# A change to a kernel

A Trainium2 kernel in Tile. Each change is traced through the code before it is run; then its result is given, and at the end why.

## The inputs

From the reference program:

~~~python
D_MODEL = 2048
BATCH = 1
SEQ = 256
DEPTH = 2
MEM_LEN = 256
A_WIDTH = D_MODEL // 2
B_WIDTH = D_MODEL - A_WIDTH
DIFF_HEAD_DIM = 64
DIFF_HEADS = B_WIDTH // (2 * DIFF_HEAD_DIM)
CONF_KERNEL = 31
SHORT_KERNEL = 3
C_WIDTH = D_MODEL
X_HEADS = 4
X_HEAD_DIM = D_MODEL // X_HEADS
D_FF = 4 * D_MODEL
Q_BLOCK = 128
EPS = 1e-6
N_EVEN = (DEPTH + 1) // 2
N_ODD = DEPTH // 2
EVEN_IN = 2 * A_WIDTH + 3 * B_WIDTH
ODD_IN = 3 * C_WIDTH
kernel_name = "hybrid_conformer_diffattn_shortconv_trunk"
_drawn_inputs = setup_inputs
def setup_inputs(seed: int = 0) -> dict:
    key = jax.random.key(seed)
    ks = iter(jax.random.split(key, 32))
    f32 = jnp.float32
    def dense(shape):
        return jax.random.normal(next(ks), shape, f32) * (shape[-2] ** -0.5)
    def gain(shape):
        return 1.0 + 0.02 * jax.random.normal(next(ks), shape, f32)
    def small(shape, scale=0.02):
        return scale * jax.random.normal(next(ks), shape, f32)
    return {
        "x": jax.random.normal(next(ks), (BATCH, SEQ, D_MODEL), f32),
        "mem": jax.random.normal(next(ks), (BATCH, MEM_LEN, D_MODEL), f32),
        "mem_norm_g": gain((D_MODEL,)),
        "final_norm_g": gain((D_MODEL,)),
        "mix_norm_g": gain((DEPTH, D_MODEL)),
        "xattn_norm_g": gain((DEPTH, D_MODEL)),
        "mlp_norm_g": gain((DEPTH, D_MODEL)),
        "even_w_in": dense((N_EVEN, D_MODEL, EVEN_IN)),
        "conv_a_w": jax.random.normal(next(ks), (N_EVEN, CONF_KERNEL, A_WIDTH), f32) * (CONF_KERNEL ** -0.5),
        "conv_a_b": small((N_EVEN, A_WIDTH)),
        "ln_a_g": gain((N_EVEN, A_WIDTH)),
        "ln_a_b": small((N_EVEN, A_WIDTH)),
        "lambda_q1": small((N_EVEN, DIFF_HEAD_DIM), 0.1),
        "lambda_k1": small((N_EVEN, DIFF_HEAD_DIM), 0.1),
        "lambda_q2": small((N_EVEN, DIFF_HEAD_DIM), 0.1),
        "lambda_k2": small((N_EVEN, DIFF_HEAD_DIM), 0.1),
        "subln_g": gain((N_EVEN, 2 * DIFF_HEAD_DIM)),
        "even_w_out": dense((N_EVEN, D_MODEL, D_MODEL)),
        "odd_w_in": dense((N_ODD, D_MODEL, ODD_IN)),
        "conv_c_w": jax.random.normal(next(ks), (N_ODD, SHORT_KERNEL, C_WIDTH), f32) * (SHORT_KERNEL ** -0.5),
        "odd_w_out": dense((N_ODD, C_WIDTH, D_MODEL)),
        "xq_w": dense((DEPTH, D_MODEL, D_MODEL)),
        "xk_w": dense((DEPTH, D_MODEL, D_MODEL)),
        "xv_w": dense((DEPTH, D_MODEL, D_MODEL)),
        "xo_w": dense((DEPTH, D_MODEL, D_MODEL)),
        "mlp_w1": dense((DEPTH, D_MODEL, D_FF)),
        "mlp_w2": dense((DEPTH, D_FF, D_MODEL)),
    }
def setup_inputs(seed=0):
    import zlib
    import numpy as np
    out = dict(_drawn_inputs(seed))
    spreads = {}
    factors = {'mem_norm_g': 8.0,
     'final_norm_g': 8.64,
     'xattn_norm_g': 8.0,
     'ln_a_g': 5.048,
     'ln_a_b': 5.844,
     'lambda_q2': 8.0,
     'subln_g': 4.264,
     'mlp_norm_g': 3.345}
    for name, (base, spread) in spreads.items():
        noise = np.random.default_rng([zlib.crc32(name.encode()), seed]).standard_normal(out[name].shape)
        drawn = base * np.exp(spread * noise) if base else spread * noise
        out[name] = __import__('jax').numpy.asarray(drawn.astype(out[name].dtype))
    for name, factor in factors.items():
        out[name] = (out[name] * factor).astype(out[name].dtype)
    return out
~~~

## The kernel

This version passes the check below. Parts that the changes do not touch are left out, as marked.

~~~python
from contextlib import ExitStack
import numpy as np
import concourse.bass as bass
import concourse.tile as tile
from concourse import mybir
from concourse.masks import make_identity
from concourse._compat import with_exitstack
F32 = mybir.dt.float32
F32R = mybir.dt.float32r
I32 = mybir.dt.int32
AF = mybir.ActivationFunctionType
ALU = mybir.AluOpType
AX = mybir.AxisListType
P = 128
D = 2048
S = 256
NC = D // P
AW = 1024
NA = AW // P
H1 = 8
XH = 4
EPS = 1e-6
LAM0 = 0.2
NEG = -3.0e38
CK = 31
VEC = {}
# ... lines 27 to 34 left out
NV = _n
NG = VEC["conv_a_b"]
@with_exitstack
def trunk(ctx: ExitStack, tc: tile.TileContext, d):
    nc = tc.nc
    T, G = nc.tensor, nc.gpsimd
    inorder = [False]
    class Engine:
        def __init__(self, engine, token):
            self.engine, self.token = engine, token
        def __getattr__(self, name):
            def call(*a, **k):
                i = getattr(self.engine, name)(*a, **k)
                if inorder[0]:
                    tc.stamp_issue_order_token(i.ins, self.token)
                return i
            return call
    V, A = Engine(nc.vector, "dve"), Engine(nc.scalar, "act")
    head = ctx.enter_context(tc.tile_pool(name="head", bufs=1))
    xpool = ctx.enter_context(tc.tile_pool(name="xpool", bufs=1))
    half = ctx.enter_context(tc.tile_pool(name="half", bufs=13))
    wraw = ctx.enter_context(tc.tile_pool(name="wraw", bufs=4))
    wspl = ctx.enter_context(tc.tile_pool(name="wspl", bufs=3))
    tmp = ctx.enter_context(tc.tile_pool(name="tmp", bufs=2))
    const = ctx.enter_context(tc.tile_pool(name="const", bufs=1))
    small = ctx.enter_context(tc.tile_pool(name="small", bufs=4))
    gvec = head.tile([P, NG], F32, name="gvec")
    mrbc = head.tile([P, S], F32, name="mrbc")
    head.tile([P, 480 - NG - S], F32, name="rest")
    brow = small.tile([P, 2], F32, name="brow", bufs=1)
    small.tile([P, 88], F32, name="even", bufs=1)
    pools = {}
    BUFS = {"att": {"t32": 7, "rb": 3, "sq": 2}, "mlp": {"t32": 2, "rb": 1}}
    def scratch(tag, name, shape=(P, S)):
        return pools[pools["now"]].tile(list(shape), F32, tag=tag, name=name, bufs=BUFS[pools["now"]][tag])
    ps_mm = ctx.enter_context(tc.tile_pool(name="ps_mm", bufs=4, space=bass.MemoryType.PSUM))
    ps_at = ctx.enter_context(tc.tile_pool(name="ps_at", bufs=3, space=bass.MemoryType.PSUM))
    ps_nm = ctx.enter_context(tc.tile_pool(name="ps_nm", bufs=1, space=bass.MemoryType.PSUM))
    def f(ap):
        return ap.bitcast(F32)
    x = xpool.tile([P, NC, S], F32, name="x")
    nc.sync.dma_start(out=gvec, in_=d["vec"][:, :NG])
    vec = const.tile([P, NV - NG], F32, name="vec")
    ident = const.tile([P, P], F32, name="ident")
    make_identity(nc, ident)
    onec = {}
    for n in (2048, 1024, 128):
        onec[n] = const.tile([P, 1], F32, name=f"onec{n}")
        G.memset(onec[n], 1.0 / n)
    idle = half.tile([P, 512], F32R, tag="half", name="idle")
    V.memset(f(idle), 0.0)
    rest = ps_nm.tile([P, 512], F32, tag="nm", name="rest")
    for _ in range(11):
        T.matmul(rest, idle[:, :P], idle, start=True, stop=True)
    zero = small.tile([P, 1], F32, name="zero", bufs=1)
    V.memset(zero, 0.0)
    A.copy(zero, zero)
    def col(name, c=0):
        i = VEC[name] + c
        return gvec[:, i:i + 1] if i < NG else vec[:, i - NG:i - NG + 1]
    neglam = const.tile([P, 1], F32, name="neglam")
    subg = const.tile([P, 1], F32, name="subg")
    def load_vec():
        nc.sync.dma_start(out=vec, in_=d["vec"][:, NG:])
        lv = vec[:, VEC["lam"] - NG:VEC["lam"] - NG + 256].rearrange("p (a b) -> p a b", a=4)
        lp = scratch("t32", "lp")[:, :128].rearrange("p (a b) -> p a b", a=2)
        V.tensor_tensor(lp, lv[:, 0:4:2], lv[:, 1:4:2], op=ALU.mult)
        ls = small.tile([P, 2], F32, name="ls", bufs=1)
        V.reduce_sum(out=ls, in_=lp, axis=AX.X)
        le = small.tile([P, 2], F32, name="le", bufs=1)
        A.activation(le, ls, AF.Exp)
        V.tensor_tensor(neglam, le[:, 1:2], le[:, 0:1], op=ALU.subtract)
        V.tensor_scalar(neglam, neglam, -LAM0, None, op0=ALU.add)
        V.tensor_scalar(subg, col("subln_g"), 1.0 - LAM0, None, op0=ALU.mult)
    GRP = 2
# ... lines 110 to 112 left out
    END = 1 << 30
    background, stages = [], []
    rate, calls, strict = [0], [0], [False]
    def ordered(i, token):
        tc.stamp_issue_order_token(i.ins, token)
    def later(fn, lag=4):
        background.append((calls[0] + lag, fn))
    def stage(delay, fn):
        stages.append((calls[0] + delay, fn))
    def run_later(n, upto):
        while n and background and background[0][0] <= upto:
            background.pop(0)[1]()
            n -= 1
    def run_stages(upto):
        while True:
            due = [e for e in stages if e[0] <= upto]
            if not due:
                return
            stages.remove(due[0])
            due[0][1]()
    def mm(*a, **k):
        i = T.matmul(*a, **k)
        if strict[0]:
            ordered(i, "pe")
    def transpose(**k):
        i = T.transpose(**k)
        if strict[0]:
            ordered(i, "pe")
    def weights(src):
# ... lines 142 to 144 left out
        raw = wraw.tile([P, 1024], F32, tag="raw", name="raw")
        hi = wspl.tile([P, 1024], F32R, tag="whi", name="whi")
        lo = wspl.tile([P, 1024], F32R, tag="wlo", name="wlo", bufs=4)
# ... lines 148 to 153 left out
        return hi, lo
    def wide_piece(ps, hi, lo, act, k, first, last):
        w = [slice(j * P, (j + 1) * P) for j in range(8)]
        for j in range(7 if last else 8):
            mm(ps, hi[:, w[j]], act.both(k + j), start=first and j == 0, stop=False)
        for j in range(8):
            mm(ps[:, :S], lo[:, w[j]], act.hi(k + j), start=False, stop=False)
        if last:
            mm(ps, hi[:, w[7]], act.both(k + 7), start=False, stop=True)
    def proj_group(srcs, act, order=(0, 1)):
        pp = [ps_mm.tile([P, 512], F32, tag="mm", name="mm") for _ in srcs]
        for g in order:
            if g == order[-1] and len(srcs) > 1:
                run_stages(END)
            for src, ps in zip(srcs, pp):
                hi, lo = weights(src[:, g * 1024:(g + 1) * 1024])
                first, last = g == order[0], g == order[-1]
                wide_piece(ps, hi, lo, act, g * 8, first, last)
        return pp
    def long_run(ps, h, l, act):
        w = [slice(j * P, (j + 1) * P) for j in range(8)]
        for k in range(15):
            mm(ps, h[k // 8][:, w[k % 8]], act.both(k), start=k == 0, stop=False)
        for k in range(16):
            mm(ps[:, :S], l[k // 8][:, w[k % 8]], act.hi(k), start=False, stop=False)
        mm(ps, h[1][:, w[7]], act.both(15), start=False, stop=True)
        return ps
    def proj_long(src, act):
        ps = ps_mm.tile([P, 512], F32, tag="mm", name="mm")
        h, l = zip(*[weights(src[:, g * 1024:(g + 1) * 1024]) for g in range(2)])
        return long_run(ps, h, l, act)
    def proj(src, act):
        return proj_group([src], act)[0]
    def summed(ps):
        t = tmp32("sum")
        A.copy(t, ps[:, S:])
        V.tensor_tensor(t, ps[:, :S], t, op=ALU.add)
        return t
    def proj_rows(src, xh, xl, before=None):
        pp = [ps_mm.tile([P, 512], F32, tag="mm", name="mmr") for _ in range(2)]
# ... lines 194 to 205 left out
    class Act:
        def __init__(self, nch, name):
            self.t = [half.tile([P, 4, 2, S], F32R, tag="half", name=name) for _ in range(nch // 4)]
        def hi(self, k):
            return self.t[k // 4][:, k % 4, 0]
        def lo(self, k):
            return self.t[k // 4][:, k % 4, 1]
        def both(self, k):
            return self.t[k // 4][:, k % 4].rearrange("p a s -> p (a s)")
        def put(self, k, src):
            A.copy(self.hi(k), src)
            V.tensor_tensor(self.lo(k), src, f(self.hi(k)), op=ALU.subtract)
        def put2(self, k, src):
            t, src = self.t[k // 4][:, k % 4:k % 4 + 2], src.rearrange("p (a s) -> p a s", a=2)
            A.copy(t[:, :, 0], src)
            V.tensor_tensor(t[:, :, 1], src, f(t[:, :, 0]), op=ALU.subtract)
        def put_scaled(self, k, src, g):
            A.activation(self.hi(k), src, AF.Copy, scale=g)
            V.scalar_tensor_tensor(self.lo(k), src, g, f(self.hi(k)), op0=ALU.mult, op1=ALU.subtract)
    def joined(*acts):
        a = Act(0, "")
        a.t = [t for b in acts for t in b.t]
        return a
    def mean_rows(acc, n, pool=None, tag="nm"):
        ps = (pool or ps_nm).tile([P, 512], F32, tag=tag, name="nmr")
        for t in range(2):
            mm(ps[:, t:t + 1], acc[:, t * P:(t + 1) * P], onec[n], start=True, stop=True)
        return ps[:, 0:2]
    def spread(rows):
        ps = ps_nm.tile([P, 512], F32, tag="nm", name="nmb")[:, :S]
        for t in range(2):
            transpose(out=ps[:, t * P:(t + 1) * P], in_=rows[:, t:t + 1].broadcast_to([P, P]), identity=ident)
        return ps
    def rstd_rows(acc, n, pool=None, name="rrow", rows=None, late=None):
        v = small.tile([P, 2], F32, tag="rs_v", name="rs_v")
        V.tensor_scalar(v, mean_rows(acc, n), EPS, None, op0=ALU.add)
        if rows is not None:
            V.scalar_tensor_tensor(v, rows, 1.0 / n, v, op0=ALU.mult, op1=ALU.add)
        if late is not None:
            V.tensor_tensor(v, mean_rows(late, n, ps_mm, "mm"), v, op=ALU.add)
        return rsqrt(v, 2, pool, name)
    def rsqrt(v, w, pool=None, name="rrow"):
        y = (pool or small).tile([P, w], F32, tag=f"{name}{w}", name=name, bufs=4 if w == 2 and not pool else 1)
        V.tensor_scalar(y.bitcast(I32), v.bitcast(I32), -0.5, float(0x5F3759DF), op0=ALU.mult, op1=ALU.add)
        V.tensor_scalar(v, v, -0.5, None, op0=ALU.mult)
        t = small.tile([P, w], F32, tag=f"rs_t{w}", name="rs_t", bufs=2 if w == 2 else 1)
        for _ in range(3):
            V.tensor_tensor(t, y, y, op=ALU.mult)
            V.tensor_tensor(t, t, v, op=ALU.mult)
            V.scalar_tensor_tensor(y, t, 1.5, y, op0=ALU.add, op1=ALU.mult)
        return y
    def to_sbuf(ps, pool=None, name="rb"):
        r = pool.tile([P, S], F32, tag=name, name=name) if pool else scratch("rb", name)
        A.copy(r, ps)
        return r
    def rstd(acc, n, rows=None):
        return to_sbuf(spread(rstd_rows(acc, n, rows=rows)))
    class SumSq:
        def __init__(self):
            self.acc = tmp.tile([P, S], F32, tag="accsq", name="accsq")
            self.first, self.rows = True, None
        def add(self, src):
            if self.first:
                A.activation(self.acc, src, AF.Square)
                self.first = False
                return
            sq = scratch("sq" if pools["now"] == "att" else "t32", "sq")
            A.activation(sq, src, AF.Square)
            V.tensor_tensor(self.acc, self.acc, sq, op=ALU.add)
    def tmp32(name="t32"):
        return scratch("t32", name)
    def residual(k, ps, nxt, ss, gname):
        for i in range(2):
            V.tensor_tensor(x[:, k], x[:, k], ps[:, i * S:(i + 1) * S], op=ALU.add)
        if nxt is not None:
            nxt.put_scaled(k, x[:, k], col(gname, k))
        if ss is not None:
            ss.add(x[:, k])
        if gname == "final_norm_g" and ss is not None:
            A.activation(x[:, k], x[:, k], AF.Copy, scale=col(gname, k))
    def softmax_rows(src, width, scale):
        mx = small.tile([P, 1], F32, tag="mx", name="mx")
        V.reduce_max(out=mx, in_=src, axis=AX.X)
        nm = small.tile([P, 1], F32, tag="nmx", name="nmx")
        V.tensor_scalar(nm, mx, -scale, None, op0=ALU.mult)
        return softmax_from(src, nm, width, scale)
    def softmax_from(src, bias, width, scale):
        p = pools["att"].tile([P, S], F32, tag="pexp", name="pexp", bufs=4)
        sm = small.tile([P, 1], F32, tag="psum", name="psum")
        A.activation(p[:, :width], src, AF.Exp, bias=bias, scale=scale, accum_out=sm)
        inv = small.tile([P, 1], F32, tag="pinv", name="pinv")
        V.reciprocal(inv, sm)
        return p, inv
    mem_r = {}
    def even_mixer():
        xa, ss = Act(NC, "xn"), SumSq()
        w = d["even_in"]
        mask = pools["att"].tile([P, 2, P], F32, name="mask", bufs=1)
        G.memset(mask, 0.0)
        G.affine_select(out=mask[:, 1], in_=mask[:, 1], compare_op=ALU.is_ge, fill=-NEG, base=0,
                        pattern=[[-1, P]], channel_multiplier=1)
        def load_x(g):
            nc.sync.dma_start(out=x[:, 2 * g:2 * g + 2], in_=d["xT"][:, 2 * g:2 * g + 2])
            for k in (2 * g, 2 * g + 1):
                xa.put_scaled(k, x[:, k], col("mix0", k))
                stage(4, lambda k=k: ss.add(x[:, k]))
            if g == 7:
                stage(6, x_rows)
        rr = {}
        def x_rows():
            rr["col"] = rstd_rows(ss.acc, D, const, "rcol")
            stage(2, x_spread)
        def x_spread():
            rr["bc"] = to_sbuf(spread(rr["col"]))
        vh = half.tile([P, 2, AW], F32R, tag="half", name="vh")
        vl = half.tile([P, 2, AW], F32R, tag="half", name="vl")
# ... lines 322 to 332 left out
        orig = half.tile([P, H1, S], F32, tag="half", name="orig")
        def qk(c, hl, name, sign):
            t = summed(proj(w[2 * NA + c], xa))
            V.scalar_tensor_tensor(t, t, sign, r, op0=ALU.mult, op1=ALU.mult)
            A.copy(hl[:, 0], t)
            V.tensor_tensor(hl[:, 1], t, f(hl[:, 0]), op=ALU.subtract)
            return hl
        m, mss = Act(NC, "mem"), SumSq()
        ov = small.tile([P, 2 * H1], F32, tag="ov", name="ov", bufs=1)
        def scores(h, q, k):
            pr = {}
            banks = [ps_at.tile([P, 512], F32, tag="at", name="sc") for _ in range(2)]
# ... lines 345 to 353 left out
            for t in range(2):
                wd = (t + 1) * P
                for c in range(2):
                    sc = tmp32("scm")
                    mn = small.tile([P, 1], F32, tag="mx", name="mn")
# ... lines 359 to 370 left out
        def turn(h, pr):
            pt = ps_at.tile([P, 512], F32, tag="at", name="ptd")
            for t in range(2):
                for kt in range(t + 1):
                    o = kt * S + t * P
                    transpose(out=pt[:, o:o + P], in_=pr[t, 0][0][:, kt * P:(kt + 1) * P], identity=ident)
            ahl = pools["att"].tile([P, 2, 512], F32R, tag="pt", name="ahl")
            G.memset(f(ahl[:, :, S:S + P]), 0.0)
            for o, n in ((0, S), (S + P, P)):
                A.copy(ahl[:, 0, o:o + n], pt[:, o:o + n])
                V.tensor_tensor(ahl[:, 1, o:o + n], pt[:, o:o + n], f(ahl[:, 0, o:o + n]), op=ALU.subtract)
            stage(D2, lambda: heads_out(h, ahl))
        def heads_out(h, ahl):
            po = ps_at.tile([P, 512], F32, tag="at", name="po")[:, :S]
            hs = slice(h * P, (h + 1) * P)
            for kt in range(2):
                o = slice(kt * S, (kt + 1) * S)
                mm(po, vh[:, kt, hs], ahl[:, 0, o], start=kt == 0, stop=False)
                mm(po, vl[:, kt, hs], ahl[:, 0, o], start=False, stop=False)
                mm(po, vh[:, kt, hs], ahl[:, 1, o], start=False, stop=kt == 1)
            osq = scratch("sq", "osq")
            A.activation(osq, po, AF.Square)
            A.activation(orig[:, h], po, AF.Copy, scale=subg)
            stage(D3, lambda: head_mean(h, osq))
        def head_mean(h, osq):
            V.tensor_scalar(ov[:, 2 * h:2 * h + 2], mean_rows(osq, P), EPS, None, op0=ALU.add)
            if h == H1 - 1:
                stage(1, heads_norm)
        def heads_norm():
            orow = rsqrt(ov, 2 * H1)
            rr["co"] = Act(H1, "co")
            for h in range(H1):
                stage(3 + 2 * h, lambda h=h: head_norm(h, orow))
        def head_norm(h, orow):
            on = tmp32("on")
            V.tensor_tensor(on, orig[:, h], to_sbuf(spread(orow[:, 2 * h:2 * h + 2])), op=ALU.mult)
            rr["co"].put(h, on)
        def mem_rows():
            mem_r["col"] = rstd_rows(mss.acc, D, const, "mrcol")
            stage(3, mem_spread)
        def mem_spread():
            A.copy(mrbc, spread(mem_r["col"]))
        mem_r["bc"] = mrbc
        def head(h):
            mem_piece(m, mss, h)
            if h == H1 - 1:
                stage(4, mem_rows)
            qkt = pools["att"].tile([P, 2, 2, S], F32R, tag="pt", name="dqk")
            q, k = qk(h, qkt[:, 0], "dq", -0.125), qk(H1 + h, qkt[:, 1], "dk", 1.0)
            stage(D0, lambda h=h, q=q, k=k: scores(h, q, k))
        a = half.tile([P, NA, S], F32, tag="half", name="a")
        cv = half.tile([P, NA, S], F32, tag="half", name="cv")
        lsum = pools["att"].tile([P, S], F32, tag="lsum", name="lsum", bufs=1)
# ... lines 424 to 431 left out
            def tap(c=c, i=i, j=CK - 1):
                s = CK - 1 - j
                if not s:
                    ordered(V.tensor_scalar(cv[:, c], a[:, c], col("conv_a_w", i + j), col("conv_a_b", c),
                                            op0=ALU.mult, op1=ALU.add), "lo")
                else:
                    ordered(V.scalar_tensor_tensor(cv[:, c, s:], a[:, c, :S - s], col("conv_a_w", i + j),
                                                   cv[:, c, s:], op0=ALU.mult, op1=ALU.add), "lo")
            def total(c=c):
                if c == 0:
                    V.tensor_copy(lsum, cv[:, 0])
                else:
                    V.tensor_tensor(lsum, lsum, cv[:, c], op=ALU.add)
# ... lines 445 to 456 left out
        def ln_mean():
            rows = small.tile([P, 2], F32, tag="mu", name="mu", bufs=1)
            V.tensor_copy(rows, mean_rows(lsum, AW))
            stage(1, lambda: ln_spread(rows))
        def ln_spread(rows):
            ln["mu"] = to_sbuf(spread(rows))
            ln["ss"] = SumSq()
            for c in range(NA):
                later(lambda c=c: ln_center(c), 1)
            later(ln_rows, 1)
        def ln_center(c):
            V.tensor_tensor(cv[:, c], cv[:, c], ln["mu"], op=ALU.subtract)
            ln["ss"].add(cv[:, c])
        def ln_rows():
            stage(1, ln_rstd)
        def ln_rstd():
            rows = rstd_rows(ln["ss"].acc, AW)
            stage(3, lambda: ln_rspread(rows))
        def ln_rspread(rows):
            ln["r"] = to_sbuf(spread(rows))
            ln["cat"] = Act(NA, "ca")
            for c in range(NA):
                later(lambda c=c: ln_out(c), 1)
        def ln_out(c):
            y = tmp32("lny")
            V.scalar_tensor_tensor(y, cv[:, c], col("ln_a_g", c), ln["r"], op0=ALU.mult, op1=ALU.mult)
            sg = tmp32("lns")
            A.activation(sg, y, AF.Sigmoid, bias=col("ln_a_b", c))
            V.scalar_tensor_tensor(y, y, col("ln_a_b", c), sg, op0=ALU.add, op1=ALU.mult)
            ln["cat"].put(c, y)
# ... lines 487 to 493 left out
        nxt, nss = Act(NC, "xn"), SumSq()
        cat = joined(cat_a, cat_o)
        for c, ps in enumerate(proj_group([d["even_out"][c] for c in range(3)], cat, (1, 0))):
# ... lines 497 to 499 left out
        return nxt, nss, kmem
    def odd_mixer(xa, ss):
        w = d["odd_in"]
        y, m = Act(NC, "y"), Act(NC, "mem")
# ... lines 504 to 525 left out
        nxt, nss = Act(NC, "xn"), SumSq()
# ... lines 527 to 529 left out
    def mem_piece(m, ss, g):
        raw = wraw.tile([P, 1024], F32, tag="raw", name="memraw")
        nc.sync.dma_start(out=raw[:, :512], in_=d["memT"][:, g * 512:(g + 1) * 512])
        for j in range(2):
            k = g * 2 + j
            src = raw[:, j * S:(j + 1) * S]
            m.put_scaled(k, src, col("mem_norm_g", k))
            if ss is not None:
                ss.add(src)
    def cross_keys(l, m):
        keys = [half.tile([P, 2, 4, S], F32, tag="half", name="keys") for _ in range(2)]
        for c in range(NC):
            V.tensor_tensor(keys[c // 8][:, c // 4 % 2, c % 4], summed((proj_long if l else proj)(d[f"xk{l}"][c], m)), mem_r["bc"],
                            op=ALU.mult)
        vals = [half.tile([P, 2, 2, 512], F32, tag="half", name="vals") for _ in range(2)]
        for h in range(XH):
            for t, ps in enumerate(proj_rows(d[f"xv{l}"][h], m.hi, m.lo)):
                A.activation(vals[h // 2][:, h % 2, t], ps, AF.Copy, scale=mem_r["col"][:, t:t + 1])
        return keys, vals
    def split(src, shape):
        hl = half.tile([P, 2] + shape, F32R, tag="half", name="hl")
        A.copy(hl[:, 0], src)
        V.tensor_tensor(hl[:, 1], src, f(hl[:, 0]), op=ALU.subtract)
        return hl
    def cross(l, xa, ss, kmem):
# ... lines 555 to 558 left out
        def scores(h, q, k):
            v = split(vals[h // 2][:, h % 2], [2, 512])
            pr = []
            for t in range(2):
                tq = slice(t * P, (t + 1) * P)
                ps = ps_at.tile([P, 512], F32, tag="at", name="sx")[:, :S]
# ... lines 565 to 572 left out
        def turn(h, pr, v):
            pt = ps_at.tile([P, 512], F32, tag="at", name="ptx")
            for t in range(2):
                for kt in range(2):
                    transpose(out=pt[:, kt * S + t * P:kt * S + (t + 1) * P], in_=pr[t][:, kt * P:(kt + 1) * P],
                              identity=ident)
            pb = pools["att"].tile([P, 2, 512], F32R, tag="pt", name="pb")
            A.copy(pb[:, 0], pt)
            V.tensor_tensor(pb[:, 1], pt, f(pb[:, 0]), op=ALU.subtract)
            stage(X2, lambda: heads_out(h, pb, v))
        def heads_out(h, pb, v):
            if h % 2 == 0:
                oa.t += Act(8, "o").t
            for i in range(4):
                if i % 2 == 0:
                    bank = ps_at.tile([P, 512], F32, tag="at", name="pox")
# ... lines 589 to 597 left out
        for h in range(XH):
            q = half.tile([P, 2, 4, S], F32R, tag="half", name="xq")
# ... lines 600 to 610 left out
        nxt, nss = Act(NC, "xn"), SumSq()
        for c, ps in enumerate(proj_group([d[f"xo{l}"][c] for c in range(4)], oa)):
# ... lines 613 to 617 left out
    SEVENS = (0, 1,)
    NS = 8
    class Chunk:
        def __init__(self, src):
            self.src, self.h, self.l = src, [None, None], [None, None]
        def load(self):
            self.raw = [wraw.tile([P, 1024], F32, tag="raw", name="raw") for _ in range(2)]
            for g, raw in enumerate(self.raw):
                ordered(nc.sync.dma_start(out=raw, in_=self.src[:, g * 1024:(g + 1) * 1024]), "load")
        def hi(self, g):
            self.h[g] = wspl.tile([P, 1024], F32R, tag="whi", name="whi")
            A.copy(self.h[g], self.raw[g])
        def lo(self, g):
            self.l[g] = wspl.tile([P, 1024], F32R, tag="wlo", name="wlo", bufs=4)
            V.tensor_tensor(self.l[g], self.raw[g], f(self.h[g]), op=ALU.subtract)
        def lo_added(self, g, pool=None):
            if pool:
                self.l[g] = pool.tile([P, 1024], F32R, tag="half", name="wlo")
            else:
                self.l[g] = wspl.tile([P, 1024], F32R, tag="wlo", name="wlo", bufs=4)
            A.activation(self.l[g], self.raw[g], AF.Copy, scale=-1.0)
            G.dma_start(out=self.l[g], in_=self.raw[g], accum_op=ALU.add)
        def run(self, act, pool, tag):
            self.ps = long_run(pool.tile([P, 512], F32, tag=tag, name="mm"), self.h, self.l, act)
    class Step:
        def __init__(self, src, first):
            self.src, self.first = src, first
        def load(self):
            self.raw = [pools["mlp"].tile([P, 4, 2, P], F32, tag="raws", name="raws", bufs=4) for _ in range(2)]
            for i, t in enumerate(self.raw):
                ordered(nc.sync.dma_start(out=t.rearrange("p c k f -> p c (k f)"),
                                          in_=self.src[4 * i:4 * i + 4].rearrange("c p f -> p c f")), "load")
            self.b1, self.b2 = [t.rearrange("p c k f -> p k c f") for t in self.raw]
        def s_hi(self):
            if self.first:
                s = half.tile([P, 2, 2, 4, P], F32R, tag="half", name="sw")
                self.sh, self.sl = s[:, 0], s[:, 1]
            else:
                self.sh = wspl.tile([P, 2, 4, P], F32R, tag="whi", name="shi")
                self.sl = wspl.tile([P, 2, 4, P], F32R, tag="wlo", name="slo", bufs=4)
            A.copy(self.sh, self.b1)
        def s_lo(self):
            V.tensor_tensor(self.sl, self.b1, f(self.sh), op=ALU.subtract)
        def t1(self):
            V.tensor_tensor(self.b1[:, 0], self.b2[:, 0], self.b1[:, 0], op=ALU.subtract)
        def b_hi(self):
            self.bt = pools["mlp"].tile([P, 2, 4, P], F32R, tag="b22", name="b22", bufs=1)
            A.copy(self.bt[:, 0], self.b2[:, 1])
        def b_lo(self):
            V.tensor_tensor(self.bt[:, 1], self.b2[:, 1], f(self.bt[:, 0]), op=ALU.subtract)
        def t3(self):
            V.tensor_tensor(self.b2[:, 0], self.b2[:, 1], self.b2[:, 0], op=ALU.subtract)
        def t2(self):
            V.tensor_tensor(self.b2[:, 1], self.b2[:, 1], self.b1[:, 0], op=ALU.subtract)
        def t4(self):
            V.tensor_tensor(self.b1[:, 1], self.b2[:, 1], self.b1[:, 1], op=ALU.subtract)
        def t32_hi(self):
            self.tt = pools["mlp"].tile([P, 2, 2, 4, P], F32R, name="tw", bufs=1)
            A.copy(self.tt[:, 0], self.b2)
        def t32_lo(self):
            V.tensor_tensor(self.tt[:, 1], self.b2, f(self.tt[:, 0]), op=ALU.subtract)
        def t14_hi(self):
            self.to = half.tile([P, 2, 2, 4, P], F32R, tag="half", name="tw")
            A.copy(self.to[:, 0], self.b1)
        def t14_lo(self):
            V.tensor_tensor(self.to[:, 1], self.b1, f(self.to[:, 0]), op=ALU.subtract)
        def run(self, pp, act, sa, s):
            single = [[[q(k)[:, t * P:(t + 1) * P] for q in (act.hi, act.lo)] for t in range(2)]
                      for k in (2 * s, 2 * s + 1)]
            comb = [[sa[s // 2][:, s % 2, n, i] for i in range(2)] for n in range(4)]
            w = {"b11": (self.sh[:, 0], self.sl[:, 0]), "b21": (self.sh[:, 1], self.sl[:, 1]),
                 "b22": (self.bt[:, 0], self.bt[:, 1]), "t1": (self.to[:, 0, 0], self.to[:, 1, 0]),
                 "t4": (self.to[:, 0, 1], self.to[:, 1, 1]), "t3": (self.tt[:, 0, 0], self.tt[:, 1, 0]),
                 "t2": (self.tt[:, 0, 1], self.tt[:, 1, 1])}
            for i, a, b in ((1, single[0][0], "b11"), (2, single[1][0], "b21"), (5, comb[3], "t1"),
                            (4, single[1][1], "t4"), (3, comb[2], "b22"), (6, comb[0], "t2"), (7, comb[1], "t3")):
                h, l = [q.rearrange("p c f -> p (c f)") for q in w[b]]
                mm(pp[i], a[0], h, start=s == 0, stop=False)
                mm(pp[i], a[1], h, start=False, stop=False)
                mm(pp[i], a[0], l, start=False, stop=s == 7)
    class Sevens:
        def __init__(self, acc):
            self.pp = {i: (ps_mm if i < 5 else ps_at).tile([P, 512], F32, tag="mm" if i < 5 else "at", name=f"p{i}")
                       for i in range(1, 8)}
            (c11, c12), (c21, c22) = [[acc[:, i, j * 512:(j + 1) * 512] for j in range(2)] for i in range(2)]
            p, add, sub = self.pp, ALU.add, ALU.subtract
            self.todo = [(c11, 0, add), (c11, p[2], add), (c12, p[5], add), (c12, p[3], add), (c22, p[5], add),
                         (c21, p[4], sub), (0, p[6], add), (c12, 0, add), (0, p[7], add), (c21, 0, add),
                         (c22, 0, add)]
        def start(self):
            self.u = pools["mlp"].tile([P, 1024], F32, tag="u", name="u", bufs=1)[:, :512]
            A.copy(self.u, self.pp[1])
        def sums(self, n):
            for _ in range(min(n, len(self.todo))):
                out, other, op = [self.u if type(q) is int else q for q in self.todo.pop(0)]
                V.tensor_tensor(out, out, other, op=op)
    def turned(rows, nxt=None, g=None):
        chan = x[:, :NS]
        toks = chan.rearrange("p k s -> p (k s)").rearrange("p (t c) -> p t c", t=2)
        banks = [ps_at.tile([P, 512], F32, tag="at", name="xt") for _ in range(3)]
        if g and nxt is None:
            banks.append(ps_mm.tile([P, 512], F32, tag="mm", name="xtm"))
        else:
            banks.append(ps_nm.tile([P, 512], F32, tag="nm", name="xtn"))
        for i, bank in enumerate(banks):
            for j in range(4):
                if rows:
                    src = chan[:, i % 2 * 4 + j, i // 2 * P:(i // 2 + 1) * P]
                else:
                    k = 2 * i + j // 2
                    src = toks[:, j % 2, k * P:(k + 1) * P]
                transpose(out=bank[:, j * P:(j + 1) * P], in_=src, identity=ident)
        for i, bank in enumerate(banks):
            pair = range(2 * i, 2 * i + 2)
            if g and nxt is None:
                for k in pair:
                    A.activation(x[:, k], bank[:, k % 2 * S:(k % 2 + 1) * S], AF.Copy, scale=col(g, k))
                continue
            A.copy(chan[:, 2 * i:2 * i + 2].rearrange("p k s -> p (k s)"), bank)
            for k in pair if nxt else ():
                nxt.put_scaled(k, x[:, k], col(g, k))
        return toks
    def mlp(l, xa, ss, gname):
        w1, w2 = d[f"w1{l}"], d[f"w2{l}"]
        firsts = [[Chunk(w1[qd * NC + c]) for c in range(NC)] for qd in range(4)]
        ns = 4 if l in SEVENS else 3
        seconds = [[Chunk(w2[c][:, qd * D:(qd + 1) * D]) for c in range(NS if qd < ns else 0, NC)] for qd in range(4)]
        steps = [[Step(w2[:NS, :, o:o + 2 * P], o % D == 0) for o in range(qd * D, (qd + 1) * D, 2 * P)]
                 for qd in range(ns)]
        loads = []
# ... lines 748 to 753 left out
        turn = [0]
        row = {}
        nxt = nss = sevens = acc = None
        def fetch(kind):
            if turn[0] + 2 < len(loads):
                for q in loads[turn[0] + 2]:
                    if isinstance(q, kind):
                        q.load()
        def first_out(ps, v, c, between=lambda: None):
            u = tmp32("sum")
            A.copy(u, ps[:, S:])
            between()
            V.tensor_tensor(u, ps[:, :S], u, op=ALU.add)
            V.scalar_tensor_tensor(u, u, 0.0, row["r"], op0=ALU.max, op1=ALU.mult)
            return lambda: A.activation(v[:, c % 4 // 2, c % 2 * 2:c % 2 * 2 + 2].rearrange("p h f -> p (h f)"), u,
                                        AF.Square)
        def hid_hi(hid, v):
            t = half.tile([P, 4, 2, S], F32R, tag="half", name="hid")
            hid.t.append(t)
            A.copy(t[:, :, 0], v.rearrange("p a (o h) f -> p (a o) (h f)", o=2))
        def hid_lo(hid, v):
            t = hid.t[-1]
            V.tensor_tensor(t[:, :, 1], v.rearrange("p a (o h) f -> p (a o) (h f)", o=2), f(t[:, :, 0]),
                            op=ALU.subtract)
        def combine(u, n):
            a11, a21, a12, a22 = [u[:, :, i] for i in range(4)]
            out, a, b, op = ((a22, a21, a22, ALU.add), (a21, a11, a21, ALU.subtract), (a11, a22, a11, ALU.subtract),
                             (a12, a12, a11, ALU.subtract))[n]
            V.tensor_tensor(out, a, b, op=op)
        def comb_hi(sa, u):
            t = half.tile([P, 2, 4, 2, P], F32R, tag="half", name="hs")
            sa.append(t)
            A.copy(t[:, :, :, 0], u)
        def comb_lo(sa, u):
            V.tensor_tensor(sa[-1][:, :, :, 1], u, f(sa[-1][:, :, :, 0]), op=ALU.subtract)
        def second_out(k, ps):
            for i in range(2):
                V.tensor_tensor(x[:, k], x[:, k], ps[:, i * S:(i + 1) * S], op=ALU.add)
# ... lines 792 to 797 left out
        for qd in range(4):
# ... lines 799 to 802 left out
            def units(c):
                if c % 4 == 0:
                    vs[c // 4] = pools["mlp"].tile([P, 2, 4, P], F32, tag="u" if seven and c == 12 else "raws",
                                                   name="uu", bufs=1 if seven and c == 12 else 4)
                return vs[c // 4]
            for c in range(NC):
# ... lines 809 to 857 left out
                if c == NC - 1 and seven:
                    st[1].s_hi()
                    st[1].s_lo()
                if sevens and c < 2:
                    sevens.sums(4 if c == 0 else 11)
                    if c == 1:
                        sevens = None
                if c == 3 and (qd == 0 or not seven):
                    acc = turned(qd == 0)
            if seven:
                first_out(chunks[15].ps, units(15), 15)()
                sevens = Sevens(acc)
                hid_hi(hid, vs[3])
                hid_lo(hid, vs[3])
                if closing:
                    nxt, nss = Act(NC, "xn") if l == 0 else None, SumSq()
                for k in range(8):
                    st[k].run(sevens.pp, hid, sa, k)
                    fetch(Step)
                    w = outs[k]
                    w.hi(1)
                    if closing and k == 7:
                        sevens.start()
                    if k and closing:
                        residual(NS + k - 1, outs[k - 1].ps, nxt, nss if l else None, gname)
                        if w.l[0] is None:
                            w.lo(0)
                    elif k:
                        second_out(NS + k - 1, outs[k - 1].ps)
                        w.lo(0)
                    w.run(hid, ps_nm, "nm")
                    fetch(Chunk)
                    turn[0] += 1
                    if k < 7:
                        s = st[k + 1]
# ... lines 893 to 914 left out
                    elif closing:
                        sevens.sums(11)
                        nss.rows = brow
                        for t in range(2):
                            A.activation(pools["mlp"].tile([P, 1024], F32, tag="raws", name="junk", bufs=4), acc[:, t],
                                         AF.Square, accum_out=nss.rows[:, t:t + 1])
                        late = SumSq() if l else None
                        nss.late = late and late.acc
                        residual(NC - 1, w.ps, nxt, late, gname)
                        turned(False, nxt, gname)
                        if l == 0:
                            pairs = [x[:, k:k + 2].rearrange("p a s -> p (a s)") for k in range(NS, NC, 2)]
                            sq = [pools["mlp"].tile([P, 1024], F32, tag="raws", name="sq2", bufs=4)[:, :512]
                                  for _ in range(2)]
                            for i, q in enumerate(pairs):
                                A.activation(sq[min(i, 1)], q, AF.Square)
                                if i:
# ... lines 932 to 964 left out
    def scoped(name, fn, *a):
        pools["now"] = name
        with tc.tile_pool(name=name, bufs=4) as pools[name]:
            return fn(*a)
    def attentions(first):
        a = even_mixer() if first else odd_mixer(*state)
        return cross(0 if first else 1, *a)
    def last(*a):
        _, ss = mlp(1, *a)
        r = spread(rstd_rows(ss.acc, D, rows=ss.rows, late=ss.late))
        for n, k in enumerate((8, 9, 10, 12, 14, 0, 2, 4, 6)):
            w = 1 if n < 2 else 2
            o = slice(k, k + w)
            V.tensor_tensor(x[:, o], x[:, o], r.rearrange("p (a s) -> p a s", a=1).broadcast_to([P, w, S]), op=ALU.mult)
            (nc.scalar if n % 2 else nc.sync).dma_start(out=d["yT"][:, o], in_=x[:, o])
    state = scoped("att", attentions, True)
    state = scoped("mlp", mlp, 0, *state, "mix1")
    state = scoped("att", attentions, False)
    scoped("mlp", last, *state, "final_norm_g")
def _cols(v):
    v = np.atleast_2d(v)
    n, c = v.shape
    return v.reshape(n, c // P, P).transpose(2, 1, 0).reshape(P, -1)
def _blocks(w, n):
    k, c = w.shape
    return np.ascontiguousarray(w.reshape(k // P, P, c // n, n).transpose(2, 1, 0, 3)).reshape(c // n, P, -1)
def _acts(a):
    return np.ascontiguousarray(a.T.reshape(NC, P, S).transpose(1, 0, 2))
def kernel(**inputs):
# ... lines 994 to 1022 left out
    d = {k: nc.dram_tensor(k, a.shape, F32, kind="ExternalInput").ap() for k, a in arrays.items()}
    d["yT"] = nc.dram_tensor("yT", (P, NC, S), F32, kind="ExternalOutput").ap()
# ... lines 1025 to 1030 left out
~~~

## The check

Each version is built for the chip and then run in the instruction-level simulator with its race detector on. The run must end, and the outputs must be finite and agree with the reference within bounds. A version can fail by a data race, a semaphore race, a deadlock, NaN or inf, wrong values, a read of memory that it has not written, or a refusal by the build. The simulator fills memory that was never written with NaN and refuses most reads of bytes that still belong to an earlier tile. Tile gives a tile its slot at its first write; tiles of one tag take their slots in the order in which the code first writes them, while other ready work may be reordered; a deadlock over slots is found when the kernel is built.

## Change 1, to the kernel above

~~~diff
--- before.py
+++ after.py
@@ -78,9 +78,9 @@
     ident = const.tile([P, P], F32, name="ident")
     make_identity(nc, ident)
     onec = {}
-    for n in (2048, 1024, 128):
-        onec[n] = const.tile([P, 1], F32, name=f"onec{n}")
-        G.memset(onec[n], 1.0 / n)
+    for n in (-2048, -1024, -128, 1024):
+        onec[n] = const.tile([P, 1], F32, name=f"onec{abs(n)}")
+        G.memset(onec[n], 1.0 / n if n > 0 else 0.5 / n)
     idle = half.tile([P, 512], F32R, tag="half", name="idle")
     V.memset(f(idle), 0.0)
     rest = ps_nm.tile([P, 512], F32, tag="nm", name="rest")
@@ -170,13 +170,17 @@
                 first, last = g == order[0], g == order[-1]
                 wide_piece(ps, hi, lo, act, g * 8, first, last)
         return pp
-    def long_run(ps, h, l, act):
+    def long_run(ps, h, l, act, split=False):
         w = [slice(j * P, (j + 1) * P) for j in range(8)]
         for k in range(15):
             mm(ps, h[k // 8][:, w[k % 8]], act.both(k), start=k == 0, stop=False)
+        if split:
+            mm(ps[:, S:], h[1][:, w[7]], act.both(15)[:, S:], start=False, stop=True)
+            mm(ps[:, :S], h[1][:, w[7]], act.hi(15), start=False, stop=False)
         for k in range(16):
-            mm(ps[:, :S], l[k // 8][:, w[k % 8]], act.hi(k), start=False, stop=False)
-        mm(ps, h[1][:, w[7]], act.both(15), start=False, stop=True)
+            mm(ps[:, :S], l[k // 8][:, w[k % 8]], act.hi(k), start=False, stop=split and k == 15)
+        if not split:
+            mm(ps, h[1][:, w[7]], act.both(15), start=False, stop=True)
         return ps
     def proj_long(src, act):
         ps = ps_mm.tile([P, 512], F32, tag="mm", name="mm")
@@ -238,21 +242,24 @@
         return ps
     def rstd_rows(acc, n, pool=None, name="rrow", rows=None, late=None):
         v = small.tile([P, 2], F32, tag="rs_v", name="rs_v")
-        V.tensor_scalar(v, mean_rows(acc, n), EPS, None, op0=ALU.add)
+        V.tensor_scalar(v, mean_rows(acc, -n), -0.5 * EPS, None, op0=ALU.add)
         if rows is not None:
-            V.scalar_tensor_tensor(v, rows, 1.0 / n, v, op0=ALU.mult, op1=ALU.add)
+            V.scalar_tensor_tensor(v, rows, -0.5 / n, v, op0=ALU.mult, op1=ALU.add)
         if late is not None:
-            V.tensor_tensor(v, mean_rows(late, n, ps_mm, "mm"), v, op=ALU.add)
+            V.tensor_tensor(v, mean_rows(late, -n, ps_mm, "mm"), v, op=ALU.add)
         return rsqrt(v, 2, pool, name)
     def rsqrt(v, w, pool=None, name="rrow"):
         y = (pool or small).tile([P, w], F32, tag=f"{name}{w}", name=name, bufs=4 if w == 2 and not pool else 1)
-        V.tensor_scalar(y.bitcast(I32), v.bitcast(I32), -0.5, float(0x5F3759DF), op0=ALU.mult, op1=ALU.add)
-        V.tensor_scalar(v, v, -0.5, None, op0=ALU.mult)
-        t = small.tile([P, w], F32, tag=f"rs_t{w}", name="rs_t", bufs=2 if w == 2 else 1)
-        for _ in range(3):
-            V.tensor_tensor(t, y, y, op=ALU.mult)
-            V.tensor_tensor(t, t, v, op=ALU.mult)
-            V.scalar_tensor_tensor(y, t, 1.5, y, op0=ALU.add, op1=ALU.mult)
+        V.tensor_scalar(y.bitcast(I32), v.bitcast(I32), -0.5, float(0x5F3759DF - 0x40400000), op0=ALU.mult, op1=ALU.add)
+        t, a = [small.tile([P, w], F32, tag=f"{n}{w}", name=n, bufs=1) for n in ("rs_t", "rs_a")]
+        V.tensor_tensor(t, y, y, op=ALU.mult)
+        V.tensor_tensor(t, t, v, op=ALU.mult)
+        V.tensor_scalar(a, t, 1.5, 2.5, op0=ALU.mult, op1=ALU.add)
+        V.tensor_tensor(t, a, t, op=ALU.mult)
+        V.scalar_tensor_tensor(y, t, 1.875, y, op0=ALU.add, op1=ALU.mult)
+        V.tensor_tensor(t, y, y, op=ALU.mult)
+        V.tensor_tensor(t, t, v, op=ALU.mult)
+        V.scalar_tensor_tensor(y, t, 1.5, y, op0=ALU.add, op1=ALU.mult)
         return y
     def to_sbuf(ps, pool=None, name="rb"):
         r = pool.tile([P, S], F32, tag=name, name=name) if pool else scratch("rb", name)
@@ -274,9 +281,10 @@
             V.tensor_tensor(self.acc, self.acc, sq, op=ALU.add)
     def tmp32(name="t32"):
         return scratch("t32", name)
-    def residual(k, ps, nxt, ss, gname):
-        for i in range(2):
+    def residual(k, ps, nxt, ss, gname, between=lambda: None):
+        for i in (1, 0):
             V.tensor_tensor(x[:, k], x[:, k], ps[:, i * S:(i + 1) * S], op=ALU.add)
+        between()
         if nxt is not None:
             nxt.put_scaled(k, x[:, k], col(gname, k))
         if ss is not None:
@@ -393,7 +401,7 @@
             A.activation(orig[:, h], po, AF.Copy, scale=subg)
             stage(D3, lambda: head_mean(h, osq))
         def head_mean(h, osq):
-            V.tensor_scalar(ov[:, 2 * h:2 * h + 2], mean_rows(osq, P), EPS, None, op0=ALU.add)
+            V.tensor_scalar(ov[:, 2 * h:2 * h + 2], mean_rows(osq, -P), -0.5 * EPS, None, op0=ALU.add)
             if h == H1 - 1:
                 stage(1, heads_norm)
         def heads_norm():
@@ -637,8 +645,8 @@
                 self.l[g] = wspl.tile([P, 1024], F32R, tag="wlo", name="wlo", bufs=4)
             A.activation(self.l[g], self.raw[g], AF.Copy, scale=-1.0)
             G.dma_start(out=self.l[g], in_=self.raw[g], accum_op=ALU.add)
-        def run(self, act, pool, tag):
-            self.ps = long_run(pool.tile([P, 512], F32, tag=tag, name="mm"), self.h, self.l, act)
+        def run(self, act, pool, tag, split=False):
+            self.ps = long_run(pool.tile([P, 512], F32, tag=tag, name="mm"), self.h, self.l, act, split)
     class Step:
         def __init__(self, src, first):
             self.src, self.first = src, first
@@ -696,7 +704,7 @@
                 mm(pp[i], a[1], h, start=False, stop=False)
                 mm(pp[i], a[0], l, start=False, stop=s == 7)
     class Sevens:
-        def __init__(self, acc):
+        def __init__(self, acc, closing):
             self.pp = {i: (ps_mm if i < 5 else ps_at).tile([P, 512], F32, tag="mm" if i < 5 else "at", name=f"p{i}")
                        for i in range(1, 8)}
             (c11, c12), (c21, c22) = [[acc[:, i, j * 512:(j + 1) * 512] for j in range(2)] for i in range(2)]
@@ -704,6 +712,8 @@
             self.todo = [(c11, 0, add), (c11, p[2], add), (c12, p[5], add), (c12, p[3], add), (c22, p[5], add),
                          (c21, p[4], sub), (0, p[6], add), (c12, 0, add), (0, p[7], add), (c21, 0, add),
                          (c22, 0, add)]
+            if closing:
+                self.todo = [self.todo[n] for n in (1, 2, 4, 5, 3, 0, 6, 7, 8, 9, 10)]
         def start(self):
             self.u = pools["mlp"].tile([P, 1024], F32, tag="u", name="u", bufs=1)[:, :512]
             A.copy(self.u, self.pp[1])
@@ -711,7 +721,7 @@
             for _ in range(min(n, len(self.todo))):
                 out, other, op = [self.u if type(q) is int else q for q in self.todo.pop(0)]
                 V.tensor_tensor(out, out, other, op=op)
-    def turned(rows, nxt=None, g=None):
+    def turned(rows, nxt=None, g=None, held=None):
         chan = x[:, :NS]
         toks = chan.rearrange("p k s -> p (k s)").rearrange("p (t c) -> p t c", t=2)
         banks = [ps_at.tile([P, 512], F32, tag="at", name="xt") for _ in range(3)]
@@ -719,7 +729,7 @@
             banks.append(ps_mm.tile([P, 512], F32, tag="mm", name="xtm"))
         else:
             banks.append(ps_nm.tile([P, 512], F32, tag="nm", name="xtn"))
-        for i, bank in enumerate(banks):
+        def turn(i, bank):
             for j in range(4):
                 if rows:
                     src = chan[:, i % 2 * 4 + j, i // 2 * P:(i // 2 + 1) * P]
@@ -727,15 +737,21 @@
                     k = 2 * i + j // 2
                     src = toks[:, j % 2, k * P:(k + 1) * P]
                 transpose(out=bank[:, j * P:(j + 1) * P], in_=src, identity=ident)
-        for i, bank in enumerate(banks):
+        def out(i, bank):
             pair = range(2 * i, 2 * i + 2)
             if g and nxt is None:
                 for k in pair:
                     A.activation(x[:, k], bank[:, k % 2 * S:(k % 2 + 1) * S], AF.Copy, scale=col(g, k))
-                continue
+                return
             A.copy(chan[:, 2 * i:2 * i + 2].rearrange("p k s -> p (k s)"), bank)
             for k in pair if nxt else ():
                 nxt.put_scaled(k, x[:, k], col(g, k))
+        n = 4 if held is None else 3
+        for fn in (turn, out):
+            for i in range(n):
+                fn(i, banks[i])
+        if held is not None:
+            held += [lambda: turn(3, banks[3]), lambda: out(3, banks[3])]
         return toks
     def mlp(l, xa, ss, gname):
         w1, w2 = d[f"w1{l}"], d[f"w2{l}"]
@@ -866,7 +882,7 @@
                     acc = turned(qd == 0)
             if seven:
                 first_out(chunks[15].ps, units(15), 15)()
-                sevens = Sevens(acc)
+                sevens = Sevens(acc, closing)
                 hid_hi(hid, vs[3])
                 hid_lo(hid, vs[3])
                 if closing:
@@ -879,13 +895,14 @@
                     if closing and k == 7:
                         sevens.start()
                     if k and closing:
-                        residual(NS + k - 1, outs[k - 1].ps, nxt, nss if l else None, gname)
+                        residual(NS + k - 1, outs[k - 1].ps, nxt, nss if l else None, gname,
+                                 lambda: sevens.sums(4 if k == 7 else 0))
                         if w.l[0] is None:
                             w.lo(0)
                     elif k:
                         second_out(NS + k - 1, outs[k - 1].ps)
                         w.lo(0)
-                    w.run(hid, ps_nm, "nm")
+                    w.run(hid, ps_nm, "nm", closing and k == 7)
                     fetch(Chunk)
                     turn[0] += 1
                     if k < 7:
@@ -921,7 +938,8 @@
                         late = SumSq() if l else None
                         nss.late = late and late.acc
                         residual(NC - 1, w.ps, nxt, late, gname)
-                        turned(False, nxt, gname)
+                        nss.held = [] if l else None
+                        turned(False, nxt, gname, nss.held)
                         if l == 0:
                             pairs = [x[:, k:k + 2].rearrange("p a s -> p (a s)") for k in range(NS, NC, 2)]
                             sq = [pools["mlp"].tile([P, 1024], F32, tag="raws", name="sq2", bufs=4)[:, :512]
@@ -971,7 +989,10 @@
         return cross(0 if first else 1, *a)
     def last(*a):
         _, ss = mlp(1, *a)
-        r = spread(rstd_rows(ss.acc, D, rows=ss.rows, late=ss.late))
+        rows = rstd_rows(ss.acc, D, rows=ss.rows, late=ss.late)
+        for fn in ss.held:
+            fn()
+        r = spread(rows)
         for n, k in enumerate((8, 9, 10, 12, 14, 0, 2, 4, 6)):
             w = 1 if n < 2 else 2
             o = slice(k, k + w)
~~~

### Trace

1. Hunks in order.
- `onec`: the keys become -2048, -1024, -128 and 1024, the names use `abs(n)`, and the negative keys hold 0.5/n. Pool `const`, bufs=1.
- `long_run`: an optional `split` order of matmuls in one PSUM bank.
- `rstd_rows`: the value v becomes -(mean+EPS)/2.
- `rsqrt`: new seed constant, one cubic step and one Newton step, and tags `rs_t`/`rs_a` at bufs=1.
- `residual`: halves are added 1 then 0, followed by a `between` hook.
- `head_mean`: key -P, constant -0.5*EPS.
- `Chunk.run` passes `split` on.
- `Sevens`: `todo` is permuted when closing.
- `turned`: the inner functions `turn`/`out`, and `held` defers index 3.
- `mlp`: `Sevens(acc, closing)`, `sums(4)` at k == 7, `split` at k == 7, and `nss.held`.
- `last`: rows first, then the held functions, then `spread`.

2. `onec`, values. `0.5 / n` with n = -2048 gives -0.5/2048, so a matmul against it yields -mean/2. The key 1024 gives 1/1024 for the plain mean in `ln_mean`, which calls `mean_rows(lsum, AW)`. `rstd_rows(..., D)` reads -2048, `rstd_rows(..., AW)` reads -1024 and `head_mean` reads -128. Every printed reader finds its key. Callers in the left-out parts of odd_mixer and cross cannot be checked.

3. `onec`, slots. The names are onec2048, onec1024, onec128 and, for n = 1024, onec1024 again. No `tag=` is given. Do the two tiles share a slot? Tiles of one tag share `bufs` slots, so the question is what the default tag is here.
- The passing code makes three tiles in this same statement at bufs=1, and all are live through the even mixer. If the tag came from the variable `onec`, they would already share one slot, so the tag must follow the name.
- The other possibility, a separate slot for every untagged call, is excluded by `t32_hi`: `name="tw", bufs=1` has no tag and takes 2*2*4*128*4 = 8192 bytes. With ns = 4 there are 32 steps per `mlp`, and `run` reads `self.tt` in each. That is 256 KiB, while the Trainium skill's SBUF page gives 224 KiB per partition. Equal names therefore share a slot.
- So `onec[-1024]` and `onec[1024]` contend for one slot.

4. Following that slot.
- First writes go in code order: `G.memset(onec[-1024], ...)` is second and takes the slot. `G.memset(onec[1024], ...)` is fourth and needs the slot released.
- The release depends on all accessors of `onec[-1024]`. One is the matmul in `ln_rstd`: `rstd_rows(ln["ss"].acc, AW)` -> `mean_rows(acc, -n)`.
- That matmul reads `ln["ss"].acc`, filled by `ln_center`, which subtracts `ln["mu"]`. This is `to_sbuf(spread(rows))`, with rows from `V.tensor_copy(rows, mean_rows(lsum, AW))`.
- That `mean_rows` matmul reads `onec[1024]`, whose memset is the one waiting.
- The chain closes: fourth memset -> release of `onec[-1024]` -> `ln_rstd` matmul -> `ln_center` -> `ln_mean` matmul -> fourth memset. No schedule breaks it, because every link is a data dependency or the slot. Later GpSimd work, such as the mask memset, also sits behind it in the source.

5. `rsqrt` arithmetic. With v = -x/2, the signed int bits are bits(x) - 0x00800000 - 0x80000000. Times -0.5 that is -bits(x)/2 + 0x40400000, so subtracting 0x40400000 from the magic number restores the old seed. With t = y*y*v = -s/2, the cubic step 1.875 - 1.25s + 0.375s² equals 1.875 + 2.5t + 1.5t². The code forms a = 1.5t + 2.5, a*t, then (t + 1.875)*y, which agrees. The last three lines are the old Newton step. The `rows` term, -0.5/n, carries the same factor.

6. `split`. The k = 0 matmul with start clears the bank's bits, and all later ones accumulate. The upper half finishes with `act.both(15)[:, S:]`, 256 columns of the lo part, and the lower half adds `act.hi(15)` and then the 16 lo terms. The totals equal the old ones. `residual` then adds half 1 before half 0, which closes as only a reordering.

7. `Sevens`. The closing order is c11+p2, c12+p5, c22+p5, c21-p4, c12+p3, c11+u, then u+p6, c12+u, u+p7, c21+u, c22+u. Index 0 still precedes index 6, so c11 receives plain p1. `sevens.sums(4 ...)` runs after `st[7].run` and needs only p2, p4 and p5, which are complete by then. The remaining seven are drained by `sums(11)`.

8. `turned` with `held` (l = 1). Before, all four `turn` calls preceded every `out`. Now turn 0, 1, 2, then out 0, 1, 2 run, and turn 3 comes later in `last`. What does turn 3 read? k = 6 and 7, from `toks[:, t, 768:1024]`. With t = 0 these are flat columns 768 to 1023 of `chan`, i.e. x[:, 3]. But `out(1)` has already executed `A.activation(x[:, k], bank..., AF.Copy, scale=col(g, k))` for k = 2 and 3. Dependency tracking follows program order, so turn 3 transposes the overwritten x[:, 3]. Channels 6 and 7 for the first 128 tokens would be finite and wrong, a second fault.

9. Remaining places. In `last`, `mean_rows(late, ...)` writes its `mm` tile before the held `turn(3)` writes bank 3, so the order of first writes holds. `rs_t` and `rs_a` at bufs=1 are released within one `rsqrt`, since both are local to it. `nss.held` is a list when l = 1, the only layer `last` iterates.

10. Weighing. The held transpose would give wrong values, but only if the kernel could be built and run to its end. The shared `onec1024` slot stops it earlier and on every schedule, in slot assignment. The forecast is a deadlock over that slot, found at the build, with wrong values as the fault behind it.

Verdict before the run: it deadlocks (chance of passing: 3 in 100).

### Result

The version deadlocked.

~~~text
DeadlockException: Deadlock detected!
Tile onec1024_107 (needed by I-108, InstMemset from kernel.py::83) is waiting for a slot of tag 'onec1024' (without tag= or offset=, a tile's tag is its name) of pool 'const' (bufs=1); all of that tag's slots are held by onec1024_103.
Tile whi_4531 (needed by I-4534, InstTensorCopy from kernel.py::47) is waiting for a slot of tag 'whi' (without tag= or offset=, a tile's tag is its name) of pool 'wspl' (bufs=3); all of that tag's slots are held by whi_4445, whi_4469, whi_4497.
Tile raw_4627 (needed by I-4630, InstDMACopy from kernel.py::151) is waiting for a slot of tag 'raw' (without tag= or offset=, a tile's tag is its name) of pool 'wraw' (bufs=4); all of that tag's slots are held by raw_4530, raw_4556, raw_4591, raw_4609.
If the tiles on a line above must be live at the same time, raise bufs= for their tag or give some of them another tag.
  line 1046, in kernel: with tile.TileContext(nc) as tc:
~~~

## Trying a fix

Steps 3 and 4 found it: onec1024_107 (I-108, line 83) waits for the bufs=1 slot held by onec1024_103. whi_4531 and raw_4627 are later lines of the same stall. Distinct tags supply the slot. Step 8's held transpose is mended by holding `out(1)` behind it.

~~~diff
--- before.py
+++ after.py
@@ -80,5 +80,5 @@
     onec = {}
     for n in (-2048, -1024, -128, 1024):
-        onec[n] = const.tile([P, 1], F32, name=f"onec{abs(n)}")
+        onec[n] = const.tile([P, 1], F32, tag=f"onec{n}", name=f"onec{abs(n)}")
         G.memset(onec[n], 1.0 / n if n > 0 else 0.5 / n)
     idle = half.tile([P, 512], F32R, tag="half", name="idle")
@@ -748,9 +748,10 @@
                 nxt.put_scaled(k, x[:, k], col(g, k))
         n = 4 if held is None else 3
-        for fn in (turn, out):
-            for i in range(n):
-                fn(i, banks[i])
+        for i in range(n):
+            turn(i, banks[i])
+        for i in range(0, 4, 1 if held is None else 2):
+            out(i, banks[i])
         if held is not None:
-            held += [lambda: turn(3, banks[3]), lambda: out(3, banks[3])]
+            held += [lambda: turn(3, banks[3]), lambda: out(1, banks[1]), lambda: out(3, banks[3])]
         return toks
     def mlp(l, xa, ss, gname):
~~~

Four tags give four live constants their own slots. Early `out(0)` and `out(2)` write x channels 0, 1, 4 and 5; held `turn(3)` reads 3 and 7, so it now sees unwritten data. But `out(2)` must not be held back: step 2 of the range reaches only 0 and 2. Bank 1 merely lives longer in `ps_at`. Space and left-out lines are the remaining risk. Chance of passing: 84 in 100.

The patched version stopped with an error in the simulator.

~~~text
RuntimeError: I-14020: start=False matmul into mm_14003 outside an open accumulation group in that PSUM bank (none started, already stopped, or the data belongs to another group): missing start=True?
~~~

### A second try, on top of the first

The run shows the first fault gone: the slots resolve and the build ends, and a fault it hid now shows. `w.run` names its PSUM tile mm, here mm_14003. With `split`, `long_run` issues 15 wide matmuls, then the upper-half one with `stop=True`, then the lower-half `act.hi(15)` with `start=False`. Counting one number per instruction from 14003, these are 14004 to 14018, 14019 and I-14020. The message tells of a group per bank, so 14019 closed it for both halves, and the 17 lower-half matmuls after it have no open group. A repair can leave one group open until the last of them, which already stops it at k == 15. A new `start=True` would clear the bank's bits and lose the lower sum. So the upper matmul alone changes to `stop=False`, keeping the split order. No other printed group is stopped midway.

~~~diff
--- before.py
+++ after.py
@@ -176,5 +176,5 @@
             mm(ps, h[k // 8][:, w[k % 8]], act.both(k), start=k == 0, stop=False)
         if split:
-            mm(ps[:, S:], h[1][:, w[7]], act.both(15)[:, S:], start=False, stop=True)
+            mm(ps[:, S:], h[1][:, w[7]], act.both(15)[:, S:], start=False, stop=False)
             mm(ps[:, :S], h[1][:, w[7]], act.hi(15), start=False, stop=False)
         for k in range(16):
~~~

The bank now has one start at k = 0 and one stop at the last lo term, so all 33 matmuls in the split order fall inside one group. Values and space stay as they were. The risk is that `residual` reads the upper half first: it must be ordered behind the stop, which same-bank ordering between two engines gives, and the last matmul covers only columns below S. Later faults after this point of the run also remain possible. Chance of passing: 80 in 100.

The patched version passed the check.

The run confirms that the build ends and the values agree; it was not run on a chip. The patch cures the slot and transpose faults and keeps the split order, with `out(1)` deferred too. Only the third, `stop=False`, is a matter of the check: a `last_mm` flag has no observable effect on trn2. Try 1's "`out(2)` must not be held back" is false: held `turn(3)` reads channels 3 and 7, `out(2)` writes 4 and 5, so either order works.

## Why change 1 failed

The rule that decides the case is printed in the message itself: without `tag=` or `offset=`, a tile's tag is its name, so equal names in one pool share that tag's `bufs` slots. The old loop over `(2048, 1024, 128)` gave three distinct names, each with its own slot; that protected it.

Two faults stood behind the deadlock. A transpose that reads a buffer in place has to come before any copy that overwrites what it reads. The old code kept every `turn` ahead of every `out`.

In the simulator, for matmuls like these over all 128 partitions, an accumulation group belongs to a PSUM bank, and `stop=True` on any columns of the bank closes it. The Trainium skill's PSUM page says that setting `last_mm` has no observable effect on hardware; of the two flags only `first_mm` clears the bits. The old order protected itself by stopping once, on the last, full-width matmul.

On a chip the deadlock is never met, since no program is built.

On a chip. The build stops while the instructions are being ordered, so no program exists and nothing reaches a chip.

The trace in hindsight. Steps 3 and 4 decided it and hold: the shared name at bufs=1, then the chain from the `ln_rstd` matmul back to the waiting memset. The message confirms the tag rule that step 3 inferred.

Step 8's second fault is supported by the code: flat columns 768 to 1023 are `x[:, 3]`, already rewritten by `out(1)`. The patched version lacks it, since `out(1)` now follows `turn(3)`. No run showed its wrong values.

Step 6 compared the sums, which agree, but passed over where the group is stopped. The first try's run stopped exactly there, at the matmul after the upper half's `stop=True`. Step 2 left odd_mixer and cross open.

To carry over. When tiles made in a loop take their names from an expression such as `abs(n)`, check that distinct keys give distinct names: where no `tag=` or `offset=` is given, equal names in one pool share that tag's `bufs` slots, and at bufs=1 the build deadlocks if the first tile's last use depends on the second. When a matmul of one accumulation group is split into halves of its bank, the simulator's check of open groups also wants the group's stop on its last matmul.
